# A change to a kernel

A Trainium2 kernel in raw Bass. Each change is traced through the code before it is run; then its result is given, and at the end why.

## The inputs

From the reference program:

~~~python
D_MODEL = 1024
BATCH = 1
SEQ = 256
DEPTH = 1
GRID_W = 64
CTX_LEN = 256
MIX_WIDTH = D_MODEL
POOL_WIDTH = MIX_WIDTH // 2
N_POOL_GROUPS = 4
POOL_GROUP_DIM = POOL_WIDTH // N_POOL_GROUPS
POOL_WINDOWS = (2, 4, 8, 16)
ATTN_WIDTH = MIX_WIDTH - POOL_WIDTH
N_HEADS = 8
HEAD_DIM = ATTN_WIDTH // N_HEADS
NA_KH = 8
NA_KW = 16
NA_QB = 16
NA_KB = 32
NA_NCB = GRID_W // NA_QB
D_FF = 4 * D_MODEL
N_MOD = 6
EPS = 1e-6
CHUNK = 64
A_HEADS = D_MODEL // 128
A_HEAD_DIM = 64
A_LEFT_CHUNKS = 8
A_BAND = A_LEFT_CHUNKS + 1
A_MAX_REL = 128
B_HEADS = D_MODEL // 128
B_Q_LORA = D_MODEL // 4
B_KV_LORA = D_MODEL // 8
B_NOPE = 64
B_ROPE = 32
B_V_DIM = 64
B_QK_DIM = B_NOPE + B_ROPE
ROPE_THETA = 10000.0
Q_BLOCK = 128
A_WIDTH = A_HEADS * A_HEAD_DIM
B_WIDTH = B_HEADS * B_V_DIM
D_MIX = A_WIDTH + B_WIDTH
IN_COLS = 3 * A_WIDTH + B_Q_LORA + B_KV_LORA + B_ROPE
D_FF_2 = ((8 * D_MODEL // 3 + 127) // 128) * 128
NEG_INF = -1e30
_drawn_inputs = setup_inputs
def setup_inputs(seed=0):
    out = dict(first_inputs(seed))
    for name, value in second_inputs(seed + 1).items():
        if name != "x":
            out[name + "_2"] = value
    return out
def setup_inputs(seed=0):
    import zlib
    import numpy as np
    out = dict(_drawn_inputs(seed))
    spreads = {}
    factors = {'rpb': 8.0,
     'ffn1_norm_2': 2.842,
     'mix_norm_2': 4.282,
     'a_q_norm_2': 8.0,
     'a_k_norm_2': 8.0,
     'b_q_lat_norm_2': 8.0,
     'b_kv_lat_norm_2': 6.834,
     'b_q_nope_norm_2': 8.0,
     'b_q_rope_norm_2': 8.0,
     'b_k_nope_norm_2': 8.0,
     'b_k_rope_norm_2': 8.0,
     'ffn2_norm_2': 2.886}
    for name, (base, spread) in spreads.items():
        noise = np.random.default_rng([zlib.crc32(name.encode()), seed]).standard_normal(out[name].shape)
        drawn = base * np.exp(spread * noise) if base else spread * noise
        out[name] = __import__('jax').numpy.asarray(drawn.astype(out[name].dtype))
    for name, factor in factors.items():
        out[name] = (out[name] * factor).astype(out[name].dtype)
    return out
~~~

## The kernel

This version passes the check below. Parts that the changes do not touch are left out, as marked.

~~~python
from contextlib import ExitStack
import numpy as np
import concourse.bass as bass
from concourse import mybir
F32 = mybir.dt.float32
F32R = mybir.dt.float32r
ALU = mybir.AluOpType
ACT = mybir.ActivationFunctionType
AX_X = mybir.AxisListType.X
P = 128
D = 1024
KT = D // P
L = 256
# ... lines 14 to 21 left out
COLS = {}
_at = 0
for _name, _n in [("ident", 128), ("cc", 16), ("sel", 2), ("b_sh1", 8), ("b_sc1", 8), ("b_sh2", 8), ("b_sc2", 8),
                  ("g_mix", 8), ("g_mlp", 8), ("pool_scale", 4), ("g_ffn1", 8), ("g_mix2", 8), ("g_ffn2", 8),
# ... lines 26 to 40 left out
            out.append(("down", down))
            down += 1
    return out + [("down", f) for f in range(down, n)]
# ... lines 44 to 50 stand in the diff
    s += [("w_out", j, 1024, "H") for j in range(8)]
    m = [("w_mod_r", j, 1024, "M") for j in range(8)]
    mi = 0
    for n, (what, f) in enumerate(mlp_order(FM, MLP_LAG)):
        if what == "down":
            s.append(("w_mlp_out", f, 1024, "H"))
        else:
            s.append(("w_mlp_in_rows", f, 1024, "H") if f < 4 else ("w_mlp_in", f - 4, 1024, "H"))
# ... lines 59 to 61 left out
    def ffn(a):
        for what, f in mlp_order(F2, FFN_LAG):
            if what == "up" and f < 2:
                s.extend((a + "_rows", 2 * f + j, 1024, "H") for j in range(2))
            elif what == "up":
                s.append((a + "_gate", f - 2, 1024, "H"))
                s.append((a + "_up", f - 2, 1024, "H"))
            else:
                s.append((a + "_down", f, 1024, "H"))
    ffn("ffn1")
    s.extend(("w_in2_l", j, 832, "H") for j in range(4))
    s.extend(("w_in2_q", j, 1024, "H") for j in range(4))
    s.extend(("w_in2_k", j, 1024, "H") for j in range(4))
# ... lines 75 to 80 left out
def build(nc, t):
    with ExitStack() as ctx:
        def sb(name, shape, dt=F32):
            return ctx.enter_context(nc.sbuf_tensor(name, shape, dt))
        def sem(name):
            return ctx.enter_context(nc.semaphore(name))
# ... lines 87 to 91 left out
        Th = sb("Th", [P, KT, 512], F32R)
        Tl = sb("Tl", [P, KT, 512], F32R)
# ... lines 94 to 98 left out
        PT = [sb(f"PT{i}", [P, 4, L]) for i in range(2)]
        big = sb("big", [P, 11776])
        st = sb("st", [P, 1152])
        ones = sb("ones", [P, P])
        ps = [ctx.enter_context(nc.psum_tensor(f"ps{i}", [P, 512], F32)) for i in range(8)]
        def col(name, a=0, b=None):
            at, n = COLS[name]
            return cols[:, at + a:at + (n if b is None else b)]
# ... lines 107 to 112 left out
        ident = col("ident")
        xn = arena[:, 0:2048].rearrange("p (t d) -> p t d", t=2)
        cx = arena[:, 2048:4096].rearrange("p (t d) -> p t d", t=2)
        xT = big[:, 6272:10368].rearrange("p (k w) -> p k w", k=KT)
        sil = big[:, 0:264].rearrange("p (k w) -> p k w", k=KT)
# ... lines 118 to 121 left out
        V = big[:, 6272:8320].rearrange("p (a b) -> p a b", a=4)
        pw = [big[:, 8320 + i * UP:8320 + (i + 1) * UP] for i in range(4)]
        dT = big[:, 9408:10432].rearrange("p (g w) -> p g w", g=4)
# ... lines 125 to 131 stand in the diff
        bufs1 = [s[:, :] for s in sc] + [big[:, 8320 + 512 * n:8320 + 512 * (n + 1)] for n in range(2)]
        bufs2 = [sc[n % 3][:, L * (n // 3):L * (n // 3 + 1)] for n in range(6)]
        fbuf = [PT[0][:, i, :] for i in range(4)]
        rbuf = [PT[1][:, i, :] for i in range(4)]
        def rows_of(buf, i):
            return buf[:, 2 * i:2 * i + 2, :].rearrange("p a b -> p (a b)")
# ... lines 138 to 151 left out
        mask = col("mask").rearrange("p (t w) -> p t w", t=2)
        half, idle = stat(8), stat(1)
        ss1, v1, r1 = stat(8), stat(4), stat(4)
        modc, A1, sc1b = stat(16), stat(16), stat(8)
# ... lines 156 to 165 left out
        H = [n for n, c in enumerate(plan) if c[3] == "H"]
        M = [n for n, c in enumerate(plan) if c[3] == "M"]
        C = [n for n, c in enumerate(plan) if c[3] == "C"]
        NH = len(H)
        CH = {plan[n][0:2]: h for h, n in enumerate(H)}
        CH_AT = {c[0:2]: n for n, c in enumerate(plan)}
        def lands(n):
            return 16 * (n // RAW + 1)
        s_raw = [sem(f"s_raw{i}") for i in range(RAW)]
        s_cols, s_late, s_x, s_cx, s_inv, s_b1, s_bA, s_g1, s_g2, s_gp, s_out = (
            sem("s_" + n) for n in ("cols", "late", "x", "cx", "inv", "b1", "bA", "g1", "g2", "gp", "out"))
        s_hi, s_lo, s_used, s_msum, s_whole = (sem("s_" + n) for n in ("hi", "lo", "used", "msum", "whole"))
# ... lines 178 to 184 stand in the diff
        s_sc, s_add, s_exp, s_rcp, s_nrm, s_tr, s_pta, s_ptd, s_pv, s_hdh, s_hdl = (
            sem("s_" + n) for n in ("sc", "add", "exp", "rcp", "nrm", "tr", "pta", "ptd", "pv", "hdh", "hdl"))
        s_part, s_sqp, s_gm, s_xadd, s_sqx, s_xnd, s_xna, s_tp, s_tTh, s_tf, s_tTl, s_ahead = (
            sem("s_" + n) for n in ("part", "sqp", "gm", "xadd", "sqx", "xnd", "xna", "tp", "tTh", "tf", "tTl",
                                    "ahead"))
        s_mra, s_mrd, s_hrP, s_hra, s_hrd, s_ra, s_fd, s_ha, s_hl = (
            sem("s_" + n) for n in ("mra", "mrd", "hrP", "hra", "hrd", "ra", "fd", "ha", "hl"))
        s_rot, s_gq8, s_latsq, s_latv, s_latr, s_lat, s_lT, s_lTh, s_lTl = (
            sem("s_" + n) for n in ("rot", "gq8", "latsq", "latv", "latr", "lat", "lT", "lTh", "lTl"))
        s_kr, s_qr, s_qksq, s_qks, s_qkv, s_qkr, s_qkn, s_qkT, s_qkTa, s_va = (
            sem("s_" + n) for n in ("kr", "qr", "qksq", "qks", "qkv", "qkr", "qkn", "qkT", "qkTa", "va"))
        s_qhsq, s_qhs, s_qhv, s_qhr, s_qhn, s_khsq, s_khs, s_khv, s_khr, s_khn, s_vb, s_thP, s_thA = (
            sem("s_" + n) for n in ("qhsq", "qhs", "qhv", "qhr", "qhn", "khsq", "khs", "khv", "khr", "khn", "vb", "thP",
                                    "thA"))
        s_fm, s_fa, s_fv = (sem("s_" + n) for n in ("fm", "fa", "fv"))
        s_table = sem("s_table")
        WIN = [3, 7, 12, 18]
        ATT = [dict(n=16, io=0, ho=0, po=0, tiles=(512, 512), heads=8, out_k=4, bufs=bufs1),
               dict(n=32, io=16, ho=8, po=4, tiles=(128, 256), heads=16, out_k=0, bufs=bufs2)]
# ... lines 204 to 210 stand in the diff
        AHEAD_B = [[4, 5], [4, 5], LB, [4, 5]]
        TURN_B = [[[0, 1, 6, 7], [0, 1, 2, 3]], [[0, 1, 6, 7], [0, 1, 2, 3]], [[0, 1, 4, 5], [0, 1, 2, 3]],
                  [[0, 1, 6, 7], [0, 1, 2, 3]]]
# ... lines 214 to 236 left out
        GAIN = [A2, col("g_ffn1"), col("g_mix2"), col("g_ffn2")]
        def xt(k, off, i):
            return (Th[:, k, off + i * P:off + (i + 1) * P], Tl[:, k, off + i * P:off + (i + 1) * P])
# ... lines 240 to 243 left out
        def bias2(h, i, n):
            j = 8 * i + h
            return arena[:, j * L:j * L + n] if h < 8 else mask[:, i, 0:n]
# ... lines 247 to 253 stand in the diff
        block = ctx.enter_context(nc.Block())
        @block.sync
        def _(e):
            row = t["rows"]
# ... lines 258 to 272 stand in the diff
                    e.dma_start(G1[:, :], row[0:1, :].partition_broadcast(P)).then_inc(s_g1, 16)
                    e.dma_start(gp[:, :], row[1:2, :].partition_broadcast(P)).then_inc(s_gp, 16)
                if n == H[20]:
                    e.dma_start(G2[:, :], row[2:3, :].partition_broadcast(P)).then_inc(s_g2, 16)
                if n == H[26]:
# ... lines 278 to 285 left out
                if n >= RAW:
                    o = n - RAW
                    if plan[o][3] == "H":
                        e.wait_ge(s_lo, H.index(o) + 1)
                    elif plan[o][3] == "M":
                        e.wait_ge(s_msum, M.index(o) + 1)
                    else:
                        e.wait_ge(s_whole, C.index(o) + 1)
# ... lines 294 to 301 left out
        def _(e):
# ... lines 303 to 309 left out
            e.wait_ge(s_T1, 16)
# ... lines 311 to 317 left out
            def rotate(i, src, cos, sin, heads, dst, s, n0):
                a, b = (u[:, 0:heads, :] for u in rab)
                e.tensor_tensor(a, src, cos[:, i, :].unsqueeze(1).broadcast_to([P, heads, 32]), ALU.mult).then_inc(s, 1)
                e.tensor_tensor(b, src, sin[:, i, :].unsqueeze(1).broadcast_to([P, heads, 32]), ALU.mult).then_inc(s, 1)
                e.wait_ge(s, n0 + 2)
                e.tensor_tensor(dst[:, :, 64:80], wide(a, heads, 0), wide(b, heads, 16), ALU.subtract).then_inc(s, 1)
                e.tensor_tensor(dst[:, :, 80:96], wide(b, heads, 0), wide(a, heads, 16), ALU.add).then_inc(s, 1)
                e.wait_ge(s, n0 + 4)
# ... lines 326 to 351 left out
        def _(e):
            split_at = [0]
            def split(upto):
                while split_at[0] <= min(upto, NH - 1):
                    h = split_at[0]
                    n, w = H[h], plan[H[h]][2]
                    e.wait_ge(s_raw[n % RAW], lands(n))
                    if h >= RING:
                        e.wait_ge(s_used, h - RING + 1)
                    e.activation(hi[h % RING][:, 0:w], raw[n % RAW][:, 0:w], ACT.Copy).then_inc(s_hi, 1)
                    split_at[0] += 1
# ... lines 363 to 365 left out
            def square(src, scale, out, s, count):
                if len(squared) >= 2:
                    e.wait_ge(*squared[-2])
                e.activation(junk[len(squared) % 2][:, 0:512], src, ACT.Square, scale=scale, accum_out=out).then_inc(s, 1)
# ... lines 370 to 379 left out
            e.activation(sil[:, :, 0:2], col("cc").rearrange("p (k c) -> p k c", c=2), ACT.Silu).then_inc(s_silu, 1)
            def first_norm(i):
                e.wait_ge((s_x, s_cx)[i // 2], 16)
                for n in range(2):
                    square(srcs[i][:, n * 512:(n + 1) * 512], 1 / 32, ss1[:, 2 * i + n:2 * i + n + 1], s_ss1, 2 * i + n + 1)
# ... lines 385 to 427 stand in the diff
            e.wait_ge(s_uz, 1)
            for g in range(4):
# ... lines 430 to 441 stand in the diff
                e.wait_ge(s_used, h + 1)
                e.activation(qT[:, a, :], ps[ROT[a]][:, 0:L], ACT.Copy, scale=0.125).then_inc(s_q, 1)
            mod_part(2)
            split(CH["w_in_k", 1])
            for a in range(4):
                h = CH["w_in_k", a]
                e.wait_ge(s_used, h + 1)
                e.activation(kT[:, a, :], ps[ROT[a]][:, :], ACT.Copy).then_inc(s_k, 1)
                if a == 2:
                    mod_part(3)
                    mod_part(4)
# ... lines 453 to 456 left out
            e.wait_ge(s_used, CH["w_in_v", 3] + 1)
            for i in range(4):
                e.activation(V[:, i, :], ps[i][:, :], ACT.Copy).then_inc(s_vv, 1)
            def attention(a, fill):
                A = ATT[a]
                nb = len(A["bufs"])
                for n in range(A["n"] + LAG + 1):
                    m = n - LAG
                    if 0 <= m < A["n"] and not by_dve(m):
# ... lines 466 to 472 left out
                        e.activation(PT[hd % 2][:, 0:nt, i * P:(i + 1) * P],
                                     ps[6][:, 0:nt * P].rearrange("p (c q) -> p c q", c=nt), ACT.Copy).then_inc(s_pta, 1)
                    m = n - LAG - 1
                    if m >= 0 and m % 4 == 3:
                        hd = m // 2
                        e.wait_ge(s_pv, A["ho"] + hd + 1)
                        e.activation(Th[:, A["out_k"] + hd // 2, L:], ps[7][:, 0:L], ACT.Copy).then_inc(s_hdh, 1)
# ... lines 480 to 485 left out
            def fill1(n):
                if n == 0:
                    for g in range(4):
# ... lines 489 to 491 left out
                        e.activation(Th[:, g, L:], ps[6 + g % 2][:, g // 2 * L:(g // 2 + 1) * L], ACT.Copy,
                                     scale=col("pool_scale", g, g + 1)).then_inc(s_pTh, 1)
# ... lines 494 to 509 left out
            def normed(b, i):
                q = rs_at(b, i, 1 if b < 2 else 0)
                e.wait_ge(s_rs, rs_n(b, i, 1 if b < 2 else 0))
                e.activation(xn[:, i, 512:1024], x[:, i, 512:1024], ACT.Copy, scale=br[:, q:q + 1]).then_inc(s_xna, 1)
            def turned(b, i):
                gain, banks = GAIN[b], TURN_B[b][i]
                for k in range(KT):
                    src = ps[banks[k % 4]][:, 0:P]
                    e.wait_ge(s_tp, t_n(b, i, k))
                    if b == 0:
                        e.activation(Th[:, k, i * P:(i + 1) * P], src, ACT.Identity, bias=sh2[:, k:k + 1],
                                     scale=gain[:, k:k + 1]).then_inc(s_tTh, 1)
                    else:
                        e.activation(Th[:, k, i * P:(i + 1) * P], src, ACT.Copy,
                                     scale=gain[:, k:k + 1]).then_inc(s_tTh, 1)
            def boundary(b):
# ... lines 526 to 532 left out
                e.wait_ge(s_used, h0)
# ... lines 534 to 616 left out
            for c, g in ((0, col("g_ql", 0, 1)), (1, col("g_ql", 1, 2)), (2, col("g_kvl"))):
                e.wait_ge(s_lT, c + 1)
                e.activation(Th[:, c, L:], ps[c][:, 0:L], ACT.Copy, scale=g).then_inc(s_lTh, 1)
            def qk_squares(p, banks, h):
                e.wait_ge(s_used, h + 1)
# ... lines 622 to 627 left out
            def qk_turned(p, banks, dst, g):
                for i in range(2):
                    e.wait_ge(s_qkT, 2 * p + i + 1)
                    e.activation(dst[:, :, i * P:(i + 1) * P], ps[banks[i]][:, :].rearrange("p (a q) -> p a q", a=4),
                                 ACT.Copy, scale=g).then_inc(s_qkTa, 1)
# ... lines 633 to 647 left out
            e.wait_ge(s_used, CH["w_uq", 1] + 1)
# ... lines 649 to 655 left out
            e.wait_ge(s_used, CH["w_in2_v", 3] + 1)
            for i in range(2):
                e.activation(Va[:, i, :], ps[VB[i]][:, :], ACT.Copy).then_inc(s_va, 1)
            split(CH["w_in2_v", 3] + RING)
            def heads_turned(dst, g, n0, m):
                i, n = divmod(m, 2)
                e.wait_ge(s_thP, n0 + m + 1)
                e.activation(dst[0:96, 4 * n:4 * n + 4, i * P:(i + 1) * P],
                             ps[FB[i][n]][0:96, :].rearrange("p (h q) -> p h q", h=4), ACT.Copy,
                             scale=cols[0:96, COLS[g][0]:COLS[g][0] + 1]).then_inc(s_thA, 1)
            def fill2(n):
# ... lines 667 to 671 left out
                for m in range(4):
                    i, c = divmod(m, 2)
                    if n == 9 + m:
                        src = ps[FB[i][c]][:, :].rearrange("p (h d) -> p h d", h=4)
                        e.wait_ge(s_used, CH["w_ukv", 0] + 1)
# ... lines 677 to 682 left out
                        e.activation(Vb[:, i, c * 256:(c + 1) * 256].rearrange("p (h d) -> p h d", h=4),
                                     src[:, :, 64:128], ACT.Copy).then_inc(s_vb, 1)
# ... lines 685 to 695 left out
            for i in range(2):
                if i == 0:
                    e.wait_ge(s_part, 5)
                else:
                    e.wait_ge(s_used, NH)
# ... lines 701 to 704 left out
                e.activation(xn[:, i, 0:512], xn[:, i, 0:512], ACT.Copy, scale=br[:, q:q + 1]).then_inc(s_fa, 1)
        @block.vector
        def _(e):
            split_at, sum_at = [0], [0]
            def sum_mod():
                m = sum_at[0]
                sum_at[0] += 1
                n = M[m]
                r, s_k = raw[n % RAW], sil[:, m, 1:2]
# ... lines 714 to 720 stand in the diff
                    e.scalar_tensor_tensor(out=acc, in0=r[:, :], scalar=s_k, in1=acc, op0=ALU.mult,
                                           op1=ALU.add).then_inc(s_msum, 1)
            def split(upto):
                while split_at[0] <= min(upto, NH - 1):
                    h = split_at[0]
                    n, w = H[h], plan[H[h]][2]
                    while sum_at[0] < len(M) and M[sum_at[0]] < n:
                        sum_mod()
                    e.wait_ge(s_hi, h + 1)
                    e.tensor_tensor(lo[h % RING][:, 0:w], raw[n % RAW][:, 0:w], hi[h % RING][:, 0:w],
                                    ALU.subtract).then_inc(s_lo, 1)
                    split_at[0] += 1
            def split_by(most, upto):
                split(min(split_at[0] + most - 1, upto))
            e.memset(ones[:, :], 1.0).then_inc(s_const, 1)
            e.memset(arena[:, 4096:4352], 0.0).then_inc(s_const, 1)
            e.wait_ge(s_cols, 16)
            e.tensor_scalar(sc1b, col("b_sc1"), 1.0, None, ALU.add).then_inc(s_sc1b, 1)
            def first_sum(i):
                e.wait_ge(s_ss1, 2 * i + 2)
                e.tensor_scalar(v1[:, i:i + 1], ss1[:, 2 * i:2 * i + 1], ss1[:, 2 * i + 1:2 * i + 2], EPS, ALU.add,
                                ALU.add).then_inc(s_v, 1)
            def first_scaled(i):
                e.wait_ge(s_rs, i + 1)
                e.tensor_scalar(dsts[i], srcs[i], r1[:, i:i + 1], None, ALU.mult).then_inc(s_xn, 1)
# ... lines 746 to 802 stand in the diff
            def window(g):
                before, n = uT[:, g, :], (WIN[g - 1] if g else 0)
                e.wait_ge(s_u, g + 1)
                e.wait_ge(s_pwz, 1)
                for s in range(g + 1):
# ... lines 808 to 811 left out
                    e.tensor_tensor(pw[s][:, e0:e1], before[:, e0 - a0:e1 - a0], before[:, e0 + a1:e1 + a1],
                                    ALU.add).then_inc(s_win, 1)
# ... lines 814 to 816 left out
                e.tensor_tensor(dT[:, g, :], before[:, 8:8 + L], inv[:, g, :], ALU.mult).then_inc(s_win, 1)
                e.wait_ge(s_win, n + 1)
                e.tensor_tensor(dT[:, g, :], dT[:, g, :], uT[:, g, 8:8 + L], ALU.subtract).then_inc(s_win, 1)
            for a in range(4):
                window(a)
                if a == 2:
# ... lines 823 to 829 stand in the diff
            e.scalar_tensor_tensor(out=A2, in0=sc2, scalar=1.0, in1=col("g_mlp"), op0=ALU.add,
                                   op1=ALU.mult).then_inc(s_A2, 1)
            for j in range(4):
                split(CH["w_in_v", j] + AHEAD)
            def mod_row_full(q, G, s_bias, n_gp):
# ... lines 835 to 839 left out
                for n in range(2):
                    sl = slice(n * 512, (n + 1) * 512)
                    e.tensor_tensor(G[:, sl], ps[bb[n]][:, :], G[:, sl], ALU.add).then_inc(s_G, 1)
                    e.wait_ge(s_G, at + 2 * n + 1)
                    e.tensor_tensor(G[:, sl], G[:, sl], gp[:, sl], ALU.mult).then_inc(s_G, 1)
            def attention(a, fill):
                A = ATT[a]
                io, nb = A["io"], len(A["bufs"])
                for n in range(A["n"] + LAG + 1):
# ... lines 849 to 860 left out
                    if m >= 0 and m % 4 == 3:
                        k = A["out_k"] + m // 4
                        e.wait_ge(s_hdh, A["po"] + m // 4 + 1)
                        e.tensor_tensor(Tl[:, k, L:], ps[7][:, 0:L], Th[:, k, L:], ALU.subtract).then_inc(s_hdl, 1)
                    if n < A["n"]:
# ... lines 866 to 868 left out
                        scale = 1.0 if a == 0 or hd < 8 else float(96 ** -0.5)
                        bias = bias1(hd, i) if a == 0 else bias2(hd, i, w)
# ... lines 871 to 873 left out
                        if a == 0:
                            e.wait_ge(s_b1, 16)
                            e.wait_ge(s_const, 2)
                            e.wait_ge(s_T1, 16)
# ... lines 878 to 881 left out
                        e.tensor_tensor_reduce(out=u, in0=ps[SB[n % 2]][:, 0:w], in1=bias, scale=-scale, scalar=3e38,
                                               op0=ALU.add, op1=ALU.min, accum_out=sm[io + n]).then_inc(s_add, 1)
                    m = n - 1
                    if 0 <= m < A["n"]:
# ... lines 886 to 889 left out
                        e.tensor_scalar(u, u, sri[io + m], None, ALU.mult).then_inc(s_nrm, 1)
                    fill(n)
            def fill1(n):
                if n == 0:
                    for g in range(4):
                        e.wait_ge(s_pTh, g + 1)
                        e.scalar_tensor_tensor(out=Tl[:, g, L:], in0=ps[6 + g % 2][:, g // 2 * L:(g // 2 + 1) * L],
                                               scalar=col("pool_scale", g, g + 1), in1=Th[:, g, L:], op0=ALU.mult,
                                               op1=ALU.subtract).then_inc(s_pTl, 1)
# ... lines 899 to 904 left out
            def sum_of_squares(b, i, which, squares, count):
                q = rs_at(b, i, which)
                e.wait_ge(squares, count)
                e.tensor_scalar(bv[:, q:q + 1], bs[:, 2 * q:2 * q + 1], bs[:, 2 * q + 1:2 * q + 2], EPS, ALU.add,
                                ALU.add).then_inc(s_v, 1)
            def gated(b, i):
                if b < 2:
                    G = (G1, G2)[b]
                    e.wait_ge(s_G, 4 * b + 4)
                    for n in (1, 0):
                        if n == 0:
                            e.wait_ge(s_sqp, 4 * b + 2 * i + 1)
                        e.tensor_tensor(sc[n][:, :], ps[ACCB[i][n]][:, :], G[:, n * 512:(n + 1) * 512],
                                        ALU.mult).then_inc(s_gm, 1)
                    sum_of_squares(b, i, 0, s_sqp, 4 * b + 2 * i + 2)
                else:
                    c = 1.0 if b == 3 else 0.5
                    for n in range(2):
                        sl = slice(n * 512, (n + 1) * 512)
                        e.scalar_tensor_tensor(out=x[:, i, sl], in0=ps[ACCB[i][n]][:, :], scalar=c, in1=x[:, i, sl],
                                               op0=ALU.mult, op1=ALU.add).then_inc(s_xadd, 1)
            def added(b, i):
                if b < 2:
# ... lines 928 to 930 left out
                    for n in range(2):
                        sl = slice(n * 512, (n + 1) * 512)
                        e.scalar_tensor_tensor(out=x[:, i, sl], in0=sc[n][:, :], scalar=br[:, q:q + 1],
                                               in1=x[:, i, sl], op0=ALU.mult, op1=ALU.add).then_inc(s_xadd, 1)
# ... lines 935 to 939 left out
            def turned(b, i):
# ... lines 941 to 945 left out
                for k in range(KT):
                    src = ps[banks[k % 4]][:, 0:P]
# ... lines 948 to 1076 left out
            def q_sums(i, n):
# ... lines 1078 to 1082 left out
                e.tensor_reduce(s[:, 4:8], o[:, :, 64:96], AX_X, ALU.add).then_inc(s_qhs, 1)
                e.wait_ge(s_qhs, 2 * m + 2)
                e.tensor_scalar(v[:, 0:4], s[:, 0:4], 1 / 64, EPS, ALU.mult, ALU.add).then_inc(s_qhv, 1)
                e.tensor_scalar(v[:, 4:8], s[:, 4:8], 1 / 32, EPS, ALU.mult, ALU.add).then_inc(s_qhv, 1)
            def q_scaled(i, n):
                m = 2 * i + n
                r, src = qh_r[m], ps[FB[i][n]][:, 0:384].rearrange("p (h d) -> p h d", h=4)
                e.wait_ge(s_qhr, m + 1)
                e.tensor_tensor(qf[:, i, 4 * n:4 * n + 4, 0:64], src[:, :, 0:64],
                                r[:, 0:4].unsqueeze(2).broadcast_to([P, 4, 64]), ALU.mult).then_inc(s_qhn, 1)
                if i:
                    e.wait_ge(s_qr, 4)
                e.tensor_tensor(ropet[:, 4 * n:4 * n + 4, :], src[:, :, 64:96],
                                r[:, 4:8].unsqueeze(2).broadcast_to([P, 4, 32]), ALU.mult).then_inc(s_qhn, 1)
# ... lines 1097 to 1116 left out
            def fill2(n):
# ... lines 1118 to 1121 left out
                for m in range(4):
                    i, c = divmod(m, 2)
                    if n == 9 + m:
                        e.wait_ge(s_khsq, m + 1)
                        e.tensor_reduce(kh_s[m], sq[m % 2][:, 0:256].rearrange("p (h d) -> p h d", h=4), AX_X,
                                        ALU.add).then_inc(s_khs, 1)
                        e.wait_ge(s_khs, m + 1)
                        e.tensor_scalar(kh_v[m], kh_s[m], 1 / 64, EPS, ALU.mult, ALU.add).then_inc(s_khv, 1)
                    if n == 10 + m:
                        e.wait_ge(s_khr, m + 1)
                        e.wait_ge(s_vb, m + 1)
                        e.tensor_tensor(kf[:, i, 4 * c:4 * c + 4, 0:64],
                                        ps[FB[i][c]][:, :].rearrange("p (h d) -> p h d", h=4)[:, :, 0:64],
                                        kh_r[m].unsqueeze(2).broadcast_to([P, 4, 64]), ALU.mult).then_inc(s_khn, 1)
# ... lines 1136 to 1143 left out
            for i in range(2):
                if i == 0:
                    e.wait_ge(s_part, 5)
                else:
                    e.wait_ge(s_used, NH)
                gated(4, i)
                added(4, i)
                for n in range(2):
                    sl = slice(n * 512, (n + 1) * 512)
                    e.wait_ge(s_xadd, x_n(4, i, n))
                    e.tensor_tensor(xn[:, i, sl], x[:, i, sl], gp[:, sl], ALU.mult).then_inc(s_fm, 1)
# ... lines 1155 to 1157 left out
                e.tensor_scalar(xn[:, i, 512:1024], xn[:, i, 512:1024], br[:, q:q + 1], None, ALU.mult).then_inc(s_fv, 1)
        @block.tensor
        def _(e):
            def split_ready(h):
                e.wait_ge(s_lo, h + 1)
                return hi[h % RING], lo[h % RING]
            def wstat_k(h, bank, c0, c1, k):
                a, b = hi[h % RING][:, k * P:(k + 1) * P], lo[h % RING][:, k * P:(k + 1) * P]
                o = ps[bank][:, 0:c1 - c0]
                e.matmul(o, a, Th[:, k, c0:c1], start=(k == 0), stop=False)
                e.matmul(o, a, Tl[:, k, c0:c1], start=False, stop=False)
                return e.matmul(o, b, Th[:, k, c0:c1], start=False, stop=(k == KT - 1))
            def wstat(h, bank, c0, c1):
                split_ready(h)
                for k in range(KT):
                    m = wstat_k(h, bank, c0, c1, k)
                m.then_inc(s_used, 1)
            def tstat(h, banks, lhs, n_w, first, last):
                a, b = split_ready(h)
# ... lines 1177 to 1184 left out
                            e.matmul(ps[banks[j][n]][:, 0:n_w], lh, b[:, at[n]:at[n] + n_w], start=False, stop=False)
                        for n in range(nb):
                            m = e.matmul(ps[banks[j][n]][:, 0:n_w], ll, a[:, at[n]:at[n] + n_w], start=False, stop=z)
# ... lines 1188 to 1255 stand in the diff
            for a in range(4):
                e.wait_ge(s_q, a + 1)
                wstat(CH["w_in_k", a], ROT[a], 0, 512)
                for n in range((24, 28, 34, 40)[a], (28, 34, 40, 40)[a]):
# ... lines 1260 to 1267 stand in the diff
                    e.wait_ge(s_k, 4)
                    for g in range(4):
                        e.wait_ge(s_win, WIN[g])
                        e.matmul(ps[6 + g % 2][:, g // 2 * L:(g // 2 + 1) * L], col("pool_w", g * P, (g + 1) * P),
# ... lines 1272 to 1274 left out
                tstat(CH["w_in_v", j], [[0], [1], [2], [3]], lhs, 512, j == 0, j == 3).then_inc(s_used, 1)
            def mod_row(src, bb):
                for n in range(2):
                    m = e.matmul(ps[bb[n]][:, :], ones[:, :], src[:, n * 512:(n + 1) * 512], start=True, stop=True)
# ... lines 1279 to 1327 left out
            def out_whole(name, k):
                lhs = [[xt(k, L, 0), xt(k, L, 1)]]
                tstat(CH[name, k], ACCB, lhs, 512, k == 0, k == 7).then_inc(s_used, 1)
            def out_first(name, k):
                return tstat(CH[name, k], [ACCB[0]], [[xt(k, L, 0)]], 512, k == 0, k == 7)
            def out_second(name, k):
                tstat(CH[name, k], [ACCB[1]], [[xt(k, L, 1)]], 512, k == 0, k == 7).then_inc(s_used, 1)
# ... lines 1335 to 1502 left out
            def fill2(n):
# ... lines 1504 to 1508 left out
                if n == 7:
                    e.wait_ge(s_thA, 4)
                    tstat(CH["w_ukv", 0], FB, [[xt(2, L, 0), xt(2, L, 1)]], 512, True, True).then_inc(s_used, 1)
# ... lines 1512 to 1538 left out
def _quarters(w):
    return np.ascontiguousarray(w.reshape(2, 4, P, 4, L).transpose(3, 0, 2, 1, 4).reshape(8, P, 1024))
# ... lines 1541 to 1543 left out
def _bias1(rpb):
# ... lines 1545 to 1547 left out
    for qr in range(4):
        for kr in range(4):
            for c in range(64):
                k0 = start[c]
# ... lines 1552 to 1558 left out
def _shape_tables():
# ... lines 1560 to 1564 left out
    def twice(a):
        a = np.concatenate([a, a], axis=1).astype(np.float32)
        return a.reshape(2, P, 32).transpose(1, 0, 2).reshape(P, 64)
# ... lines 1568 to 1573 left out
def kernel(**inputs):
# ... lines 1575 to 1579 left out
    w_mod, b_mod, w_in = v["w_mod"][0], v["b_mod"][0], v["w_in"][0]
    w_in2 = v["w_in_2"][0]
    cc = np.stack([_column(v["c_ctx"]), _column(v["c"][0])], axis=2).reshape(P, 16)
    sel = np.tile(np.eye(32, dtype=np.float32)[:, 1::-1], (4, 1))
    parts = {
        "ident": np.eye(P, dtype=np.float32), "cc": cc, "sel": sel,
        "b_sh1": _column(b_mod[0:1024]), "b_sc1": _column(b_mod[1024:2048]),
        "b_sh2": _column(b_mod[3072:4096]), "b_sc2": _column(b_mod[4096:5120]),
        "g_mix": _column(v["g_pre_mix"][0]), "g_mlp": _column(v["g_pre_mlp"][0]),
        "pool_scale": _column(v["pool_scale"][0]), "g_ffn1": _column(v["ffn1_norm_2"][0]),
        "g_mix2": _column(v["mix_norm_2"][0]), "g_ffn2": _column(v["ffn2_norm_2"][0]),
        "g_aq": np.tile(v["a_q_norm_2"][0], 2)[:, None], "g_ak": np.tile(v["a_k_norm_2"][0], 2)[:, None],
        "g_bq": np.concatenate([v["b_q_nope_norm_2"][0], ones32, ones32])[:, None],
        "g_bk": np.concatenate([v["b_k_nope_norm_2"][0], ones32, ones32])[:, None],
        "g_ql": _column(v["b_q_lat_norm_2"][0]), "g_kvl": _column(v["b_kv_lat_norm_2"][0]),
        "g_qr": np.broadcast_to(v["b_q_rope_norm_2"][0], (P, 32)),
        "g_kr": np.broadcast_to(v["b_k_rope_norm_2"][0], (P, 32)),
        "cos2": cos2, "sin2": sin2, "invd": invd, "mask": mask,
        "pool_w": v["pool_w"][0].transpose(1, 0, 2).reshape(P, 512),
    }
    arrays = {
        "cols": np.ascontiguousarray(np.concatenate([parts[k] for k in COLS], axis=1)),
        "x": v["x"][0], "ctx": v["ctx"][0],
# ... lines 1603 to 1609 stand in the diff
        "w_out": _rows(v["w_out"][0]), "w_mlp_in_rows": _row_pairs(v["w_mlp_in"][0][:, 0:512]),
        "w_mlp_in": _tiles(v["w_mlp_in"][0][:, 512:]), "w_mlp_out": _rows(v["w_mlp_out"][0]),
        "w_in2_q": _row_pairs(w_in2[:, 0:512]), "w_in2_k": _row_pairs(w_in2[:, 512:1024]),
# ... lines 1613 to 1615 left out
    for a in ("ffn1", "ffn2"):
        gate, up = v[a + "_w_gate_2"][0], v[a + "_w_up_2"][0]
        arrays[a + "_rows"] = _row_pairs(np.concatenate([gate[:, 0:L], up[:, 0:L]], axis=1))
# ... lines 1619 to 1621 left out
    arrays = {k: np.ascontiguousarray(a) for k, a in arrays.items()}
    nc = bacc.Bacc("TRN2", target_bir_lowering=False, num_devices=1)
    t = {k: nc.dram_tensor("in_" + k, a.shape, F32, kind="ExternalInput").ap() for k, a in arrays.items()}
# ... lines 1625 to 1627 left out
    return res.results[0]["out_0"].reshape(1, L, D)
~~~

## The check

Each version is built for the chip and then run in the instruction-level simulator with its race detector on. The run must end, and the outputs must be finite and agree with the reference within bounds. A version can fail by a data race, a semaphore race, a deadlock, NaN or inf, wrong values, a read of memory that it has not written, or a refusal by the build. The simulator fills memory that was never written with NaN and refuses most reads of bytes that still belong to an earlier tile. The race detector takes semaphore waits and drains, with what follows from them, as order. Queue order serves between TensorE's matmuls and transposes, except in the row-tile case below; on another engine it does not order a compute instruction's write after an earlier compute instruction's read, whatever the distance. It also counts as data races, when nothing orders them, two engines on one PSUM bank and 32-partition quadrant, reads included; two matmuls from different row tiles of one tiling mode into one bank and quadrant; and two Pool instructions in which different Q7 cores both read or both write the same 16 partitions, the cores being counted from each operand's start partition. A wait on an engine's compute instruction covers its earlier compute instructions. Most reads of SBUF or PSUM bytes last written under another tensor's name are refused, padding included.

## Change 1, to the kernel above

~~~diff
--- before.py
+++ after.py
@@ -44,7 +44,9 @@
 def stream_plan():
     c = [("w_mod_p", j, 1024, "C") for j in range(40)]
     u, q, k, v = ([("w_in_" + name, j, 1024, "H") for j in range(4)] for name in "uqkv")
-    s = c[0:12] + u[0:1] + c[12:14] + u[1:2] + c[14:16] + u[2:4]
+    s = []
+    for j in range(4):
+        s += c[4 * j:4 * j + 4] + u[j:j + 1]
     for j in range(4):
         s += q[j:j + 1] + c[16 + 2 * j:18 + 2 * j]
     s += k[0:1] + c[24:28] + k[1:2] + c[28:34] + k[2:3] + c[34:40] + k[3:4] + v
@@ -125,7 +127,7 @@
         inv = big[:, 10432:11456].rearrange("p (g w) -> p g w", g=4)
         acc = big[:, 1024:2048]
         flat = [PT[i][:, :, :].rearrange("p a b -> p (a b)") for i in range(2)]
-        part = [flat[0], acc, flat[0], flat[1], acc]
+        part = [None, None, flat[0], flat[1], acc]
         srcs = [x[:, 0, :], x[:, 1, :], cx[:, 0, :], cx[:, 1, :]]
         dsts = [xn[:, 0, :], xn[:, 1, :], cx[:, 0, :], cx[:, 1, :]]
         junk = [PT[1][:, 2 * i:2 * i + 2, :].rearrange("p a b -> p (a b)") for i in range(2)]
@@ -178,7 +180,7 @@
         s_half, s_const, s_silz, s_silu, s_sc1b, s_rowA, s_rowD, s_rowT, s_mod, s_ss1, s_v, s_rs, s_xn = (
             sem("s_" + n) for n in ("half", "const", "silz", "silu", "sc1b", "rowA", "rowD", "rowT", "mod", "ss1", "v",
                                     "rs", "xn"))
-        s_xTp, s_xTa, s_xTd, s_Th1, s_f1, s_T1 = (sem("s_" + n) for n in ("xTp", "xTa", "xTd", "Th1", "f1", "T1"))
+        s_xTp, s_xTa, s_Th1, s_T1 = (sem("s_" + n) for n in ("xTp", "xTa", "Th1", "T1"))
         s_uz, s_u, s_q, s_k, s_vv, s_pwz, s_win, s_poolp, s_pTh, s_pTl = (
             sem("s_" + n) for n in ("uz", "u", "q", "k", "vv", "pwz", "win", "poolp", "pTh", "pTl"))
         s_mrow, s_G, s_mcol, s_A2 = (sem("s_" + n) for n in ("mrow", "G", "mcol", "A2"))
@@ -204,7 +206,7 @@
         LAG = 4
         SB = [4, 5]
         ROT = [4, 5, 6, 7]
-        MODB = [0, 2, 0, 2, 0]
+        MODB = [None, None, 0, 2, 0]
         FB = [[0, 1], [2, 3]]
         ACCB = [[0, 1], [2, 3]]
         QB, KB, VB, LB = [4, 5], [6, 7], [4, 5], [6, 7]
@@ -247,7 +249,7 @@
         def pairs(u):
             return u.rearrange("p (j c) -> p j c", c=2)
         def twice(u):
-            return u.unsqueeze(2).broadcast_to([P, 8, 2])
+            return u.unsqueeze(2).broadcast_to([P, u.shape[1], 2])
         def wide(u, heads, c0):
             v = u[:, :, c0:c0 + 16]
             return v.broadcast_to([P, 8, 16]) if heads == 1 else v
@@ -258,15 +260,14 @@
             e.dma_start(cols[:, 0:EARLY], t["cols"][:, 0:EARLY]).then_inc(s_cols, 16)
             n_g1, n_gp3, n_bA = H[16], H[CH["ffn1_gate", 0]] + 8, H[CH["w_uq", 0]]
             for n, (name, j, w, kind) in enumerate(plan):
-                if n == 2:
+                if n == 0:
                     e.dma_start(x[:, :, :], t["x"].rearrange("(i p) d -> p i d", p=P)).then_inc(s_x, 16)
                 if n == CH_AT["w_in_q", 0]:
                     e.dma_start(cx, t["ctx"].rearrange("(i p) d -> p i d", p=P)).then_inc(s_cx, 16)
-                if n == H[11]:
                     e.dma_start(big[:, 10432:11456], t["invcnt"].partition_broadcast(P)).then_inc(s_inv, 16)
-                if n == H[13]:
+                if n == CH_AT["w_in_k", 0]:
                     e.dma_start(cols[:, EARLY:], t["cols"][:, EARLY:]).then_inc(s_late, 16)
-                if n == H[15]:
+                if n == CH_AT["w_in_k", 3]:
                     e.wait_ge(s_xTp, 8)
                     e.dma_start(arena[:, 0:4096], t["bias1"]).then_inc(s_b1, 16)
                 if n == n_g1:
@@ -385,43 +386,33 @@
             def mod_part(v):
                 e.wait_ge(s_whole, 8 * v + 8)
                 if v == 2:
-                    e.wait_ge(s_rowT, 1)
+                    e.wait_ge(s_rowT, 4)
                 if v == 3:
                     e.wait_ge(s_ss1, 8)
-                if v == 4:
-                    e.wait_ge(s_rowT, 2)
                 e.activation(part[v][:, 0:512], ps[MODB[v]][:, :], ACT.Copy).then_inc(s_rowA, 1)
-            def first_turned(p):
-                e.wait_ge(s_mod, 2)
-                e.wait_ge(s_xTp, p + 1)
-                for k in (2 * p, 2 * p + 1):
-                    e.activation(xT[:, k, 0:L], ps[4 + p][:, (k % 2) * L:(k % 2 + 1) * L], ACT.Copy,
-                                 scale=A1[:, 2 * k:2 * k + 1]).then_inc(s_xTa, 1)
-            def ctx_turned(p):
-                e.wait_ge(s_xTp, 5 + p)
-                for k in (2 * p, 2 * p + 1):
-                    e.activation(xT[:, k, L:], ps[2 + p % 2][:, (k % 2) * L:(k % 2 + 1) * L], ACT.Identity,
-                                 bias=modc[:, 2 * k + 1:2 * k + 2], scale=A1[:, 2 * k + 1:2 * k + 2]).then_inc(s_xTa, 1)
-                for k in (2 * p, 2 * p + 1):
-                    e.wait_ge(s_xTa, 5 + k)
-                    e.activation(Th[:, k, L:], xT[:, k, L:], ACT.Copy).then_inc(s_Th1, 1)
+            def quarter_part(j):
+                e.wait_ge(s_whole, 4 * j + 4)
+                if j >= 2:
+                    e.wait_ge(s_rowT, j - 1)
+                e.activation(rows_of(PT[0], j % 2), ps[j % 2][:, :], ACT.Copy).then_inc(s_rowA, 1)
+            def first_turned(c, j):
+                n0, sl = 8 * c + 2 * j, slice(c * L, (c + 1) * L)
+                if c == 0:
+                    e.wait_ge(s_mod, 3 * j + 3)
+                e.wait_ge(s_xTp, 4 * c + j + 1)
+                for k in (2 * j, 2 * j + 1):
+                    e.activation(xT[:, k, sl], ps[2 + j % 2][:, (k % 2) * L:(k % 2 + 1) * L], ACT.Identity,
+                                 bias=modc[:, 2 * k + c:2 * k + c + 1],
+                                 scale=A1[:, 2 * k + c:2 * k + c + 1]).then_inc(s_xTa, 1)
+                for k in (2 * j, 2 * j + 1):
+                    e.wait_ge(s_xTa, 8 * c + k + 1)
+                    e.activation(Th[:, k, sl], xT[:, k, sl], ACT.Copy).then_inc(s_Th1, 1)
             first_norm(0)
             first_norm(1)
-            mod_part(0)
-            first_turned(0)
-            first_turned(2)
-            split(1)
-            mod_part(1)
-            e.wait_ge(s_mod, 3)
-            e.wait_ge(s_xTa, 4)
-            for k in range(KT):
-                if k == 2:
-                    e.wait_ge(s_xTd, 2)
-                if k == 6:
-                    e.wait_ge(s_xTd, 4)
-                e.activation(Th[:, k, 0:L], xT[:, k, 0:L], ACT.Identity,
-                             bias=modc[:, 2 * k:2 * k + 1]).then_inc(s_Th1, 1)
-            split(3)
+            for j in range(4):
+                quarter_part(j)
+                first_turned(0, j)
+                split(j)
             first_norm(2)
             first_norm(3)
             split(4)
@@ -430,12 +421,9 @@
                 h = CH["w_in_u", g]
                 e.wait_ge(s_used, h + 1)
                 e.activation(uT[:, g, 8:8 + L], ps[ROT[g]][:, 0:L], ACT.Copy).then_inc(s_u, 1)
-                if g == 2:
-                    ctx_turned(0)
-                    ctx_turned(1)
                 if g == 3:
-                    ctx_turned(2)
-                    ctx_turned(3)
+                    for j in range(4):
+                        first_turned(1, j)
                 split(h + RING)
             for a in range(4):
                 h = CH["w_in_q", a]
@@ -714,7 +702,7 @@
                 e.wait_ge(s_raw[n % RAW], lands(n))
                 if m == 0:
                     e.wait_ge(s_silu, 1)
-                    e.wait_ge(s_rowT, 4)
+                    e.wait_ge(s_rowT, 6)
                     e.tensor_scalar(acc, r[:, :], s_k, None, ALU.mult).then_inc(s_msum, 1)
                 else:
                     e.wait_ge(s_msum, m)
@@ -746,57 +734,42 @@
             def mod_part(v):
                 e.wait_ge(s_whole, 8 * v + 8)
                 if v == 2:
-                    e.wait_ge(s_rowT, 1)
+                    e.wait_ge(s_rowT, 4)
                 if v == 3:
                     e.wait_ge(s_ss1, 8)
-                if v == 4:
-                    e.wait_ge(s_rowT, 2)
                 e.tensor_copy(part[v][:, 512:1024], ps[MODB[v] + 1][:, :]).then_inc(s_rowD, 1)
-            def first_turned(p):
-                e.wait_ge(s_mod, 2)
-                e.wait_ge(s_xTp, p + 1)
-                for k in (2 * p, 2 * p + 1):
-                    e.tensor_scalar(xT[:, k, 0:L], ps[4 + p][:, (k % 2) * L:(k % 2 + 1) * L], A1[:, 2 * k:2 * k + 1],
-                                    None, ALU.mult).then_inc(s_xTd, 1)
-            def ctx_low(p):
-                for k in (2 * p, 2 * p + 1):
-                    e.wait_ge(s_Th1, 9 + k)
-                    e.tensor_tensor(Tl[:, k, L:], xT[:, k, L:], Th[:, k, L:], ALU.subtract).then_inc(s_T1, 1)
+            def quarter_columns(j):
+                sl, bl, at = slice(4 * j, 4 * j + 4), slice(2 * j, 2 * j + 2), ps[j % 2]
+                e.wait_ge(s_rowT, j + 1)
+                e.tensor_tensor(pairs(modc[:, sl]), pairs(at[:, 4:8]), twice(col("b_sh1")[:, bl]),
+                                ALU.add).then_inc(s_mod, 1)
+                e.wait_ge(s_sc1b, 1)
+                e.tensor_tensor(pairs(A1[:, sl]), pairs(at[:, 0:4]), twice(sc1b[:, bl]), ALU.add).then_inc(s_mod, 1)
+                e.wait_ge(s_mod, 3 * j + 2)
+                e.tensor_tensor(pairs(A1[:, sl]), pairs(A1[:, sl]), twice(col("g_mix")[:, bl]),
+                                ALU.mult).then_inc(s_mod, 1)
+            def first_low(c, j):
+                sl = slice(c * L, (c + 1) * L)
+                for k in (2 * j, 2 * j + 1):
+                    e.wait_ge(s_Th1, 8 * c + k + 1)
+                    e.tensor_tensor(Tl[:, k, sl], xT[:, k, sl], Th[:, k, sl], ALU.subtract).then_inc(s_T1, 1)
             first_sum(0)
             first_sum(1)
             first_scaled(0)
             first_scaled(1)
-            mod_part(0)
-            e.wait_ge(s_rowT, 1)
-            e.wait_ge(s_sc1b, 1)
-            e.tensor_tensor(pairs(A1), pairs(ps[0][:, 0:16]), twice(sc1b), ALU.add).then_inc(s_mod, 1)
-            e.wait_ge(s_mod, 1)
-            e.tensor_tensor(pairs(A1), pairs(A1), twice(col("g_mix")), ALU.mult).then_inc(s_mod, 1)
-            first_turned(1)
-            first_turned(3)
-            split(1)
-            mod_part(1)
-            e.wait_ge(s_rowT, 2)
-            e.tensor_tensor(pairs(modc), pairs(ps[2][:, 0:16]), twice(col("b_sh1")), ALU.add).then_inc(s_mod, 1)
-            e.wait_ge(s_mod, 3)
-            e.wait_ge(s_xTd, 4)
-            for k in range(KT):
-                e.wait_ge(s_Th1, k + 1)
-                e.scalar_tensor_tensor(out=Tl[:, k, 0:L], in0=xT[:, k, 0:L], scalar=modc[:, 2 * k:2 * k + 1],
-                                       in1=Th[:, k, 0:L], op0=ALU.add, op1=ALU.subtract).then_inc(s_T1, 1)
-            split(3)
+            for j in range(4):
+                quarter_columns(j)
+                first_low(0, j)
+                split(j)
             first_sum(2)
             first_sum(3)
             first_scaled(2)
             first_scaled(3)
             split(4)
             for g in range(4):
-                if g == 2:
-                    ctx_low(0)
-                    ctx_low(1)
                 if g == 3:
-                    ctx_low(2)
-                    ctx_low(3)
+                    for j in range(4):
+                        first_low(1, j)
                 split(CH["w_in_u", g] + RING)
             mod_part(2)
             split(CH["w_in_k", 1])
@@ -823,7 +796,7 @@
                     mod_part(3)
                     mod_part(4)
                 split(CH["w_in_k", a] + 2)
-            e.wait_ge(s_rowT, 4)
+            e.wait_ge(s_rowT, 6)
             for v, dst, b in ((3, sh2, "b_sh2"), (4, sc2, "b_sc2")):
                 e.tensor_tensor(dst, ps[4][:, 8 * (v - 3):8 * (v - 2)], col(b), ALU.add).then_inc(s_mcol, 1)
             e.wait_ge(s_mcol, 2)
@@ -1188,68 +1161,83 @@
                 return m
             def mod_product(n):
                 v, quarter, kh = n // 8, n % 8 // 2, n % 2
-                at, bank, c0 = C[n], MODB[v] + quarter // 2, quarter % 2 * L
+                at, bank, c0 = C[n], MODB[v], quarter % 2 * L
+                if v < 2:
+                    bank, c0 = n // 4 % 2, n % 4 // 2 * L
+                else:
+                    bank += quarter // 2
                 e.wait_ge(s_raw[at % RAW], lands(at))
-                if n % 8 == 0 and v == 2:
-                    e.wait_ge(s_mod, 2)
-                if n % 8 == 0 and v == 3:
-                    e.wait_ge(s_mod, 3)
-                    e.wait_ge(s_xTa, 12)
-                if n % 8 == 0 and v == 4:
-                    e.wait_ge(s_rowA, 3)
-                    e.wait_ge(s_rowD, 3)
+                if n in (8, 12):
+                    e.wait_ge(s_mod, 3 * (n // 4) - 3)
+                if n == 16:
+                    e.wait_ge(s_mod, 12)
+                if n == 24:
+                    e.wait_ge(s_xTa, 16)
+                if n == 32:
+                    e.wait_ge(s_rowA, 5)
+                    e.wait_ge(s_rowD, 1)
                 for j in range(4):
                     k = 4 * kh + j
                     w = sil[:, k, 0:32] if v < 2 else sil[:, k, 1:33]
                     m = e.matmul(ps[bank][32 * j:32 * j + 32, c0:c0 + L], w, raw[at % RAW][:, j * L:(j + 1) * L],
                                  start=(kh == 0), stop=(kh == 1))
                 m.then_inc(s_whole, 1)
-            def mod_turned(v, bank, c0, rhs):
-                w = rhs.shape[1]
-                e.wait_ge(s_rowA, v + 1)
-                e.wait_ge(s_rowD, v + 1)
-                for j in range(KT):
-                    m = e.matmul(ps[bank][:, c0 + w * j:c0 + w * (j + 1)], part[v][:, j * P:(j + 1) * P], rhs, start=True,
+            def quarter_turned(j):
+                src = rows_of(PT[0], j % 2)
+                e.wait_ge(s_rowA, j + 1)
+                for b in range(4):
+                    m = e.matmul(ps[j % 2][:, 2 * b:2 * b + 2], src[:, b * P:(b + 1) * P], col("sel"), start=True,
                                  stop=True)
                 m.then_inc(s_rowT, 1)
-            def turn_rows(c, p, b):
+            def mod_turned(v, bank, c0):
+                e.wait_ge(s_rowA, v + 3)
+                e.wait_ge(s_rowD, v - 1)
+                for j in range(KT):
+                    m = e.matmul(ps[bank][:, c0 + j:c0 + j + 1], part[v][:, j * P:(j + 1) * P], ones[:, 0:1], start=True,
+                                 stop=True)
+                m.then_inc(s_rowT, 1)
+            def turn_rows(c, j):
                 e.wait_ge(s_xn, 2 * c + 2)
-                if c and p >= 2:
-                    e.wait_ge(s_xTa, 5 + 2 * p - 3)
-                for k in (2 * p, 2 * p + 1):
+                if 4 * c + j >= 2:
+                    e.wait_ge(s_xTa, 2 * (4 * c + j - 1))
+                for k in (2 * j, 2 * j + 1):
                     for i in range(2):
-                        m = e.transpose(ps[b][:, (2 * (k % 2) + i) * P:(2 * (k % 2) + i + 1) * P],
+                        m = e.transpose(ps[2 + j % 2][:, (2 * (k % 2) + i) * P:(2 * (k % 2) + i + 1) * P],
                                         dsts[2 * c + i][:, k * P:(k + 1) * P], ident)
                 m.then_inc(s_xTp, 1)
+            def u_blocks(g, k0, k1):
+                split_ready(CH["w_in_u", g])
+                for k in range(k0, k1):
+                    e.wait_ge(s_T1, k + 1)
+                    m = wstat_k(CH["w_in_u", g], ROT[g], 0, L, k)
+                if k1 == KT:
+                    m.then_inc(s_used, 1)
             e.wait_ge(s_cols, 16)
             e.wait_ge(s_silu, 1)
-            for n in range(16):
-                mod_product(n)
-                if 4 <= n < 8:
-                    turn_rows(0, n - 4, n)
-                if n == 9:
-                    mod_turned(0, 0, 0, col("sel"))
-            mod_turned(1, 2, 0, col("sel"))
-            e.wait_ge(s_xTa, 4)
-            e.wait_ge(s_xTd, 4)
+            for j in range(4):
+                mod_product(4 * j)
+                mod_product(4 * j + 1)
+                if j >= 2:
+                    u_blocks(j - 1, 0, 2 * j - 2)
+                mod_product(4 * j + 2)
+                mod_product(4 * j + 3)
+                turn_rows(0, j)
+                if j:
+                    u_blocks(0, 2 * j - 2, 2 * j)
+                quarter_turned(j)
+                for g in range(1, j):
+                    u_blocks(g, 2 * j - 2, 2 * j)
             for g in range(4):
-                h = CH["w_in_u", g]
-                split_ready(h)
-                for k in range(KT):
-                    if g == 0:
-                        e.wait_ge(s_T1, k + 1)
-                    m = wstat_k(h, ROT[g], 0, L, k)
-                m.then_inc(s_used, 1)
-                if g == 2:
-                    e.wait_ge(s_mod, 3)
-                    turn_rows(1, 0, 2)
-                    turn_rows(1, 1, 3)
+                u_blocks(g, 6 if g < 3 else 0, KT)
             for a in range(4):
                 e.wait_ge(s_u, a + 1)
                 wstat(CH["w_in_q", a], ROT[a], 0, L)
                 if a == 0:
-                    turn_rows(1, 2, 2)
-                    turn_rows(1, 3, 3)
+                    turn_rows(1, 0)
+                    turn_rows(1, 1)
+                if a == 1:
+                    turn_rows(1, 2)
+                    turn_rows(1, 3)
                 for n in range(16 + 2 * a, 18 + 2 * a):
                     mod_product(n)
             e.wait_ge(s_T1, 16)
@@ -1260,8 +1248,8 @@
                     mod_product(n)
             e.wait_ge(s_const, 1)
             e.wait_ge(s_k, 1)
-            mod_turned(3, 4, 0, ones[:, 0:1])
-            mod_turned(4, 4, 8, ones[:, 0:1])
+            mod_turned(3, 4, 0)
+            mod_turned(4, 4, 8)
             for j in range(4):
                 if j == 3:
                     e.wait_ge(s_late, 16)
@@ -1603,7 +1591,10 @@
         "rows": np.stack([b_mod[2048:3072], v["g_post_mix"][0], b_mod[5120:6144], v["g_post_mlp"][0],
                           v["final_norm_2"][0]]),
         "invcnt": invcnt, "bias1": _bias1(v["rpb"][0]), "bias2": _bias2(v["a_rel_bias_2"][0]),
-        "w_mod_p": np.concatenate([_quarters(w_mod[:, a:a + 1024]) for a in (1024, 0, 2048, 3072, 4096)]),
+        "w_mod_p": np.concatenate([
+            np.stack([_quarters(w_mod[:, a:a + 1024]).reshape(4, 2, P, 1024) for a in (1024, 0)],
+                     axis=1).reshape(16, P, 1024)] +
+            [_quarters(w_mod[:, a:a + 1024]) for a in (2048, 3072, 4096)]),
         "w_mod_r": _rows(w_mod[:, 5120:6144]),
         "w_in_u": _tiles(w_in[:, 0:512]), "w_in_q": _tiles(w_in[:, 512:1024]),
         "w_in_k": _tiles(w_in[:, 1024:1536]), "w_in_v": _row_pairs(w_in[:, 1536:2048]),
~~~

### Trace

1. The hunks in order.
- `stream_plan`: c0–c3,u0,c4–c7,u1,c8–c11,u2,c12–c15,u3, then q as before.
- `part`, `MODB`: entries 0 and 1 become None.
- Semaphores `s_xTd` and `s_f1` are dropped.
- `twice`: width taken from `u.shape[1]`.
- Sync: x at n=0; inv at q0; late cols at k0; bias1 at k3.
- ScalarE: `quarter_part`, `first_turned(c, j)`; PT[0] halves, banks 0–3, `s_rowA`, `s_xTa`, `s_Th1`.
- VectorE: `quarter_columns`, `first_low`; `s_mod`, `s_T1`; `s_rowT` waits 4 and 6.
- TensorE: `mod_product` banks, `quarter_turned`, `turn_rows`, `u_blocks`.
- Host: `w_mod_p` interleaves scale and shift quarters.

2. Does the host order match the products? `_quarters` yields (quarter, kh). Reshape (4,2,P,1024) and stack on axis 1 give (quarter, which, kh), with scale first. For n=5, bank = 1, c0 = 0, kh = 1: quarter 1, scale, second half. For n=14, bank = 3%2 = 1, c0 = 2*256/2 = 256, kh = 0: quarter 3, shift. `quarter_turned` puts b=0,1 (scale) in columns 0:4 and b=2,3 (shift) in 4:8. `quarter_columns` reads A1 from `at[:, 0:4]` and modc from `at[:, 4:8]`. Quarter j covers 256 features, blocks 2j and 2j+1, columns 4j:4j+4 of modc. `sel` puts row 1 (c) first and row 0 (ctx) second, so `2 * k + c` with c=0 is the x stream. The mapping holds.

3. Does the shift group's start=True destroy the scale sums? Per the Trainium skill's PSUM page, a first matmul clears bits over the bank and quadrant, not data. Scale is complete by n%4==2, so its data stays. Each j writes its own 32 partitions with K=128; these are column tiles, not different row tiles.

4. Banks 0 and 1. n=8 waits `s_mod` 3, all three instructions of `quarter_columns(0)`; n=12 waits 6; n=16 waits 12. ScalarE's read of quarter j is covered by TensorE's `s_rowA` j+1 wait in `quarter_turned(j)`. While VectorE reads bank j%2, TensorE writes the other bank until such a gate. No PSUM overlap follows.

5. PT[0] halves. j=2 waits `s_rowT` 1, j=3 waits 2: the turn of j-2 has read the half. `mod_part(2)` waits 4 on both engines before writing `flat[0]`. First writes are full [P,512] and precede every read. `junk` is PT[1], guarded by `s_ss1` 8 for v=3.

6. Banks 2 and 3. `turn_rows(0,2)` waits `s_xTa` 2 (bank 2 drained), (0,3) waits 4, (1,0) waits 6, (1,1) waits 8, (1,2) waits 10, (1,3) waits 12. n=24 writes bank 2 after `s_xTa` 16. Each drain count matches two increments per `first_turned`.

7. Later counts. `s_rowA`: four quarters, v2=5, v3=6, v4=7. `mod_turned(3)` waits 6 and `s_rowD` 2; v=4 waits 7 and 3. n=32 waits 5 and 1, thus v2 was evacuated from banks 0 and 1. `s_rowT` ends at 4+2=6, matching both VectorE waits. Any left-out wait with an old, smaller `s_rowA` value before `mod_row` stands behind `mod_turned(4)` on the same queue, which has already seen 7.

8. Does `u_blocks` cover every block once? u0: 0–2 at j=1, 2–4, 4–6, then 6–8. u1: 0–2 in the middle of j=2, 2–4 at its end, 4–6, 6–8. u2: 0–4 in the middle of j=3, 4–6, 6–8. u3: 0–8. Each group has its own bank ROT[g], so interleaved starts do not disturb one another. `s_used` rises in the order u0,u1,u2,u3.

9. First-phase cycle? At j=1 TensorE needs `s_T1` 2 and `s_lo` 1, from ScalarE and VectorE iteration 0, which need `quarter_turned(0)` and `turn_rows(0,0)`, already issued. At j=2 the middle block needs `s_lo` 2, from iteration 1, behind `quarter_turned(1)`, also issued. At j=3 it needs `s_lo` 3, from iteration 2, likewise. None points forward.

10. Data order. `first_turned` waits `s_mod` 3j+3, so bias and scale are ready; Th follows `s_xTa` 8c+k+1; `first_low` waits `s_Th1` 8c+k+1, later than the xT write on the same engine, and a wait covers earlier instructions. `u_blocks` waits `s_T1` k+1. The in-place A1 multiply waits `s_mod` 3j+2. All these semaphores have one incrementing engine.

11. Context phase cycle? ScalarE turns context at g==3, after g=2's `split(h + RING)`. `turn_rows(1,2)` stands in a=1 and needs `s_xTa` 10 from g==3; products 18 and 19 come after it. Plan positions: q0=20, c16=21, c17=22, q1=23, c18=24, c19=25, q2=26, q3=29, k0=32. A split at g=2 blocks only if its raw slot needs c18 (24) consumed. RING and RAW are left out. The bare `split(4)` followed by `split(h + RING)` at g=0 suggests RING 5: q3 at 29 needs position 29-RAW, harmless for RAW of 6 or more. With RING 4, q2 at 26 is harmless for RAW of 3 or more. `wstat` of q1 needs h=5, split by g=1. No printed line closes the cycle, so some risk stays with these two constants.

12. DMA moves. bias1 overwrites xn and cx. `e.wait_ge(s_xTp, 8)` is all eight `turn_rows`, of which the last four follow `s_xn` 4, and hence the scaling. Those turns need no data past q3 (position 29, with RING 5), and k3 is at 51, so sync does not starve them.

13. xT's context half overlaps V and pw. V is written after `s_used` of v3, behind TensorE's `s_T1` 16 wait. pw is behind `s_pwz`; its producer is in left-out lines, beside the printed `e.wait_ge(s_T1, 16)`, whose total remains 16.

14. Forecast: counts, banks and layout agree everywhere printed. The riskiest new access is product 8 or 12 rewriting the bank VectorE reads, closed by `e.wait_ge(s_mod, 3 * (n // 4) - 3)`. The remaining doubt is the stall of step 11, which plausible ring sizes avoid. A pass is expected.

Verdict before the run: it passes the check (chance of passing: 80 in 100).

### Result

The version passed the check.

## Why change 1 passed

A near version deadlocked:

~~~text
DeadlockException: Deadlock detected!
simulate(): machine quiescent with 34 timeline(s) still parked — deadlock:
  core 0 I-112: parked on SemWait { wait: SyncWait { sync_type: semaphore, id: 122, ant_name: Some("s_whole"), wait_mode: sem_ge_imm, wait_value: Some(19), wait_reg: None }, receive_overhead_ns: 0 }
  core 0 I-2737: parked on SemWait { wait: SyncWait { sync_type: semaphore, id: 118, ant_name: Some("s_hi"), wait_mode: sem_ge_imm, wait_value: Some(9), wait_reg: None }, receive_overhead_ns: 7 }
[cut]
~~~

From that version to this one:

~~~diff
--- before.py
+++ after.py
@@ -422,7 +422,8 @@
                 e.wait_ge(s_used, h + 1)
                 e.activation(uT[:, g, 8:8 + L], ps[ROT[g]][:, 0:L], ACT.Copy).then_inc(s_u, 1)
+                if g == 3:
+                    for j in range(4):
+                        first_turned(1, j)
                 split(h + RING)
-            for j in range(4):
-                first_turned(1, j)
             for a in range(4):
                 h = CH["w_in_q", a]
@@ -767,7 +768,8 @@
             split(4)
             for g in range(4):
+                if g == 3:
+                    for j in range(4):
+                        first_low(1, j)
                 split(CH["w_in_u", g] + RING)
-            for j in range(4):
-                first_low(1, j)
             mod_part(2)
             split(CH["w_in_k", 1])
~~~

The place that could most easily break is the ScalarE queue at g == 3. There `first_turned(1, j)` stands before `split(h + RING)`.

In the near version it stood after the loop. `s_hi` 9 means h = 8, which is `w_in_k` 0, at plan position 32. `s_whole` 19 is the sync queue waiting for c18, at position 24, before it reuses that raw slot. TensorE reaches c18 only after `turn_rows(1, 2)`, which waits for `s_xTa` 10. That needs `first_turned(1, 0)`, queued on ScalarE behind the split of h = 8. That split needs position 32, which the sync queue has not loaded, so the cycle is closed. The message names the sync and VectorE waits; the TensorE and ScalarE links are likely, read from the code.

The rule comes from the code: each queue runs in order, and a raw slot is refilled only after its consumer. With both runs the cycle gives RING 5 and RAW from 6 to 8. Here ScalarE turns the context first, c18 is consumed, and position 32 can load. The earlier split of h = 7, at position 29, needs at most position 23 released.

The VectorE move looks unnecessary (not run): `first_turned` needs no `s_T1`, and TensorE's wait for 16 comes after product 23.

On a chip. No chip run of this version is shown, and a pass in the simulator leaves that open.

The trace in hindsight. The forecast was right. Step 11 decided it: it found the chain c18, `turn_rows(1,2)`, `s_xTa` 10, and its bounds for h = 7 recount correctly (29 − 6 = 23, before c18 at 24). Its "No printed line closes the cycle" is true of this version, but the step never tested the g == 3 split of h = 8: there `first_turned(1, j)`, printed before `split(h + RING)`, is what keeps the cycle open. Step 14 names "product 8 or 12" as the riskiest access; the near run shows this queue order was the tighter place. The result settles the doubt over RING and RAW. Step 11 guessed RING, and step 7 on `mod_row` and step 13 on `s_pwz` rest on left-out lines.

To carry over. When a change moves work between prefetching splits on one in-order queue, trace the furthest chunk each split demands back through raw-slot reuse to its consumer, and check that the consumer does not need work queued behind that split.
